# A change to a kernel

A Trainium2 kernel in Tile. Each change is traced through the code before it is run; then its result is given, and at the end why.

## The inputs

From the reference program:

~~~python
D_MODEL = 1024
BATCH = 1
SEQ = 512
DEPTH = 2
CHUNK = 64
N_A_LAYERS = DEPTH // 2
N_B_LAYERS = DEPTH - N_A_LAYERS
HEAD_DIM = 64
N_MIX_HEADS = (3 * D_MODEL // 4) // HEAD_DIM
D_MIX = N_MIX_HEADS * HEAD_DIM
N_MEM_HEADS = 4
D_MEMQ = D_MODEL - D_MIX
N_MEM = 256
LORA_W = 64
LORA_A = 64
LORA_V = 32
LORA_G = 128
LN_X_EPS = 64e-5
RMS_EPS = 1e-6
LEFT_CHUNKS = 8
BAND = (LEFT_CHUNKS + 1) * CHUNK
PAD_LEN = LEFT_CHUNKS * CHUNK
REL_CLIP = 256
REL_TABLE = CHUNK + REL_CLIP
D_FF = 256 * ((8 * D_MODEL // 3 + 255) // 256)
CONV_W = 3
kernel_name = 'hybrid_rwkv7_chunkattn_yoco_mem'
~~~

The reference program's inputs, by name, type and shape:

~~~text
x: float32 [1, 512, 1024]
mem: float32 [1, 256, 1024]
mem_norm: float32 [1024]
ln1: float32 [2, 1024]
ln2: float32 [2, 1024]
w_out: float32 [2, 1024, 1024]
w_mem_kv: float32 [2, 1024, 512]
ffn_in: float32 [2, 1024, 5632]
ffn_conv: float32 [2, 3, 2816]
ffn_conv_b: float32 [2, 2816]
ffn_out: float32 [2, 2816, 1024]
a_w_in: float32 [1, 1024, 2560]
a_mu_rkv: float32 [1, 3, 768]
a_mu_x: float32 [1, 3, 1024]
a_w0: float32 [1, 768]
a_w1: float32 [1, 1024, 64]
a_w2: float32 [1, 64, 768]
a_a0: float32 [1, 768]
a_a1: float32 [1, 1024, 64]
a_a2: float32 [1, 64, 768]
a_g1: float32 [1, 1024, 128]
a_g2: float32 [1, 128, 768]
a_k_k: float32 [1, 768]
a_k_a: float32 [1, 768]
a_r_k: float32 [1, 12, 64]
a_lnx_w: float32 [1, 768]
a_lnx_b: float32 [1, 768]
a_mu_v: float32 [0, 1024]
a_v0: float32 [0, 768]
a_v1: float32 [0, 1024, 32]
a_v2: float32 [0, 32, 768]
ln_kv: float32 [1024]
w_kv: float32 [1024, 1536]
b_w_in: float32 [1, 1024, 1024]
b_rel: float32 [1, 12, 320]
ln_f: float32 [1024]
~~~

## The kernel

This version passes the check below. Parts that the changes do not touch are left out, as marked.

~~~python
import math
from contextlib import ExitStack
import numpy as np
import concourse.bass as bass
import concourse.tile as tile
from concourse import mybir
from concourse._compat import with_exitstack
F32 = mybir.dt.float32
F32R = mybir.dt.float32r
AF = mybir.ActivationFunctionType
ALU = mybir.AluOpType
AX = mybir.AxisListType
I32 = mybir.dt.int32
PSUM = bass.MemoryType.PSUM
P = 128
S = 512
# ... lines 17 to 19 left out
NMEM = 256
# ... lines 21 to 43 left out
_CST = [("ident", 128), ("ones_d", 2), ("blk1", 128), ("blkc", 128), ("hs1", 2), ("hsm", 2),
        ("m1", 128), ("i64", 64), ("x0", 128)]
# ... lines 46 to 51 left out
def _constants():
# ... lines 53 to 58 left out
    same = (i[:, None] // 64) == (i[None, :] // 64)
    put("ident", np.eye(P, dtype=f))
# ... lines 61 to 69 left out
    put("i64", (s == t).astype(f))
# ... lines 71 to 73 left out
def weave(gens, tc=None):
    live = [[g[0], float(g[1]), 0.0, 0.0, g[2] if len(g) > 2 else 0, None] for g in gens]
    now = 0.0
    while live:
# ... lines 78 to 93 left out
        cost, wait = y if isinstance(y, tuple) else (y, 0)
        now += cost
        e[2] += cost
        e[3] = now + wait
W_AT = {"whi": 0, "wlo": 32}
# ... lines 99 to 101 left out
def trunk_kernel(ctx, tc, A, out):
    nc = tc.nc
    PE, V, SC, GP = nc.tensor, nc.vector, nc.scalar, nc.gpsimd
    cp = ctx.enter_context(tc.tile_pool(name="cp", bufs=1))
# ... lines 106 to 108 left out
    def wtile(name, dt=F32R, tag=None, at=None, slot=None):
        if name in turns:
# ... lines 111 to 115 left out
            at = W_AT[name] if at is None else at
        else:
            at = at or 0
        t = wp.tile([P, 1056], dt, name=name, tag=tag or name, bufs=1 if name in turns else 2)
        return t[:, at:at + 1024]
    banks = {}
    def open_banks(stack, **n):
        for k, b in n.items():
            banks[k] = stack.enter_context(tc.tile_pool(name="ps" + k, bufs=b, space=PSUM))
    open_banks(ctx, D=2)
    cst = cp.tile([P, NCST], F32, name="cst")
    vec = cp.tile([P, NVEC + 28], F32, name="vec")[:, :NVEC]
    r1h = cp.tile([P, KD, S], F32R, name="r1h", tag="r1h")
    r1l = cp.tile([P, KD, S], F32R, name="r1l", tag="r1l")
    acc = cp.tile([P, S], F32, name="acc")
    rho = cp.tile([P, S], F32, name="rho")
    rc = cp.tile([P, 12], F32, name="rc")[:, :4]
    def C(name, lo=0, n=None):
        o, w = COFF[name]
        return cst[:, o + lo:o + lo + (w if n is None else n)]
# ... lines 136 to 139 left out
    def ps_s(shape=(P, S)):
        return banks["S"].tile(list(shape), F32, name="pss", tag="pss")
# ... lines 142 to 145 left out
    def ups():
        return ps_s((P, 8, 64))
    def open_tmp(stack, n):
        banks["tmp"] = stack.enter_context(tc.tile_pool(name="ep", bufs=n))
# ... lines 150 to 153 left out
    def split_w(raw, n, src=None, pin=lambda i: i, first=False, hold=False, at=None):
        hi = wtile("whi", at=at)
        lo = wtile("wlo", at=at)
        high = lambda: pin(SC.copy(hi[:, :n], raw))
        def low():
            if src is not None:
                pin(SC.activation(lo[:, :n], raw, AF.Copy, scale=-1.0))
                GP.dma_start(lo[:, :n], src, accum_op=ALU.add)
# ... lines 162 to 169 left out
    def raw_w(src, n=1024):
        raw = wtile("wraw", F32)
        raw_at[0] = nc.sync.dma_start(raw[:, :n], src)
        return raw[:, :n]
    def load_w(src, n=1024, lo=None, at=None):
        return split_w(raw_w(src, n), n, src if (lo_on[0] if lo is None else lo) else None, at=at)
    def mm3(ps, wh, wl, ah, al, start, stop):
        PE.matmul(ps, wh, ah, start=start, stop=False)
        PE.matmul(ps, wh, al, start=False, stop=False)
        PE.matmul(ps, wl, ah, start=False, stop=stop)
# ... lines 180 to 184 left out
    def dense(ps, units, act, order=None, start=True, stop=True):
        ks = [(w, j, k) for w, kk in units for j, k in enumerate(kk)]
        if order is not None:
            ks = [next(q for q in ks if q[2] == k) for k in order]
        for n, ((wh, wl), j, k) in enumerate(ks):
# ... lines 190 to 193 left out
        for n, ((wh, wl), j, k) in enumerate(ks):
            dense_at[0] = PE.matmul(ps, wl[:, j * P:(j + 1) * P], act(k)[0], start=False,
                                    stop=stop and n == len(ks) - 1)
            if n % 2 or n == len(ks) - 1:
# ... lines 198 to 203 left out
    def split_to(h_, l_, src):
        SC.copy(h_, src)
        V.tensor_tensor(l_, src, h_, op=ALU.subtract)
# ... lines 207 to 219 left out
    def rsqrt_steps(pool, a, n):
# ... lines 221 to 223 left out
        for _ in range(3):
# ... lines 225 to 228 left out
    def norm_tile(src, m, gain, h_, l_):
        if gain is not None and m == KD - 1:
            scaled_split(src, m, gain, h_, l_)
        sq = acc if m == 0 else tmp()
        SC.activation(sq[:], src, AF.Square)
        if m:
            V.tensor_tensor(acc[:], acc[:], sq[:], op=ALU.add)
        if gain is not None and m < KD - 1:
            scaled_split(src, m, gain, h_, l_)
    def scaled_split(src, m, gain, h_, l_):
        return (SC.activation(h_[:, m], src, AF.Copy, scale=Vc(gain, m)),
                V.scalar_tensor_tensor(l_[:, m], src, Vc(gain, m), h_[:, m], op0=ALU.mult, op1=ALU.subtract))
    norm_at = [None]
    na, nr = (cp.tile([P, 8], F32, name=n_) for n_ in ("na", "nr"))
    def norm_steps(acc_, rho_, n=4, rc_=None, tied=False, apart=False, into=(None, None), root=None):
        if tied:
            yield 0, 3000
        ps = ps_s()
        with behind_dense() if tied else ExitStack():
            for t in range(n):
                PE.matmul(ps[:, 2 * t:2 * t + 2], acc_[:, t * P:(t + 1) * P], C("ones_d"), start=True, stop=True)
        a = into[0] or cp.tile([P, 8], F32, name="rha", tag="rha")
        V.tensor_scalar(a[:, :n], ps[:, 0:2 * n:2], RMS_EPS, None, op0=ALU.add)
        r = root(cp, a[:, :n], n) if root else rsqrt_small(cp, a[:, :n], n, into[1])
        if rc_ is not None:
            V.tensor_copy(rc_[:, :n], r[:, :n])
        yield n * 220, 4000
        bc = tmp()
        norm_at[0] = V.tensor_copy(bc[:, :n * P].rearrange("p (t c) -> p t c", c=P), r[:, :n].unsqueeze(2).to_broadcast([P, n, P]))
        if apart:
            yield 0
        pt = ps_s()
        for t in range(n):
            PE.transpose(pt[:, t * P:(t + 1) * P], bc[:, t * P:(t + 1) * P], C("ident"))
        SC.copy(rho_, pt[:, :n * P])
# ... lines 264 to 279 stand in the diff
                    qt = q2 * 2 + qq
                    SC.activation(pp_[:, qq * 256:(qq + 1) * 256], ps[:, qq * 256:(qq + 1) * 256], AF.Exp,
                          bias=st[:, qt:qt + 1], accum_out=st[:, 4 + qt:5 + qt])
                V.reciprocal(st[:, 8 + q2 * 2:10 + q2 * 2], st[:, 4 + q2 * 2:6 + q2 * 2])
                for qq in range(2):
                    qt = q2 * 2 + qq
# ... lines 286 to 299 stand in the diff
                for hh in range(2):
                    hs = slice(hh * 64, hh * 64 + 64)
                    PE.matmul(pso[hs, :], vm[l][:, kt, (f * 2 + hh) * 64:(f * 2 + hh + 1) * 64], pts[f, hh, kt],
# ... lines 303 to 320 stand in the diff
            ps = ps_d()
            pre.append((w, ps))
            yield from dense(ps[:], [(w, K8)], act, order=order, stop=False)
    def out_proj(l, act, taken, xT, order, pre=(), done=()):
        for m in range(KD):
            if m < len(pre):
                w, ps = pre[m]
                run(dense(ps[:], [(w, K8)], act, order=[k for k in order if k not in done], start=False))
            else:
                w = load_w(A["w_out"][l, m])
# ... lines 331 to 335 left out
    def ffn(l, hp, U, T, new_x, xT, after=None, tokens=None):
# ... lines 337 to 342 left out
        def prod(ps, w, x, late=False):
            (wh, wl), o, *ol = w
            ol = ol[0] if ol else o
            for ks in ((0, 1, 2), (3,)) if late else (range(4),):
                for k in ks:
                    for n in range(2):
                        PE.matmul(ps, wh[:, o + k * P:o + k * P + P], x[k][n], start=k == n == 0, stop=False)
                for k in ks:
# ... lines 351 to 354 left out
        h1, h2 = slice(0, 256), slice(256, 512)
        G1, S2, G2, V2, S3, S1, V1 = range(7)
        S4 = V1
        class Seven:
# ... lines 359 to 368 left out
            def rest_apart(self):
                self.lows = [tmp(F32R) for _ in range(2)]
                for n, low in enumerate(self.lows):
                    SC.activation(low[:], self.raw[:, G2 + n], AF.Copy, scale=-1.0)
                    GP.dma_start(low[:], self.second[:, n], accum_op=ALU.add)
            def rest(self):
                self.low = wtile("wlv", tag="wraw", at=W_NARROW)
                keep(SC.activation(self.low[:], self.pair(G2), AF.Copy, scale=-1.0))
                GP.dma_start(self.low[:].rearrange("p (a s) -> p a s", a=2), self.second, accum_op=ALU.add)
            def rest1(self):
                self.slot = 1 + self.j % 2
                self.low1 = wtile("wlo", at=W_NARROW, slot=self.slot)
# ... lines 381 to 396 left out
            def high(self, what, n=1024):
                hi = wtile("whi", at=W_NARROW)
                keep(SC.copy(hi[:, :n], self.pair(what) if n > S else self.raw[:, what]))
                return hi
            def lower(self, what, hi, n=1024):
                lo = wtile("wlo", at=W_NARROW, slot={S3: 0, S4: self.slot, G1: self.slot}[what])
# ... lines 403 to 425 left out
            def frame(self, prev2, prev, nxt, norm=None, ending=None):
# ... lines 427 to 429 left out
                f1, f2, f3, self.f4 = (ps_f() for _ in range(4))
# ... lines 431 to 502 left out
        def ending():
            j = NFF - 1
            last7 = made[j - 1]
            src = A["ffn_in"][l, j]
            made[j - 2].end2()
            wg = split_w(raw_w(src[0]), 1024, src[0], keep, True, True)
# ... lines 509 to 521 left out
            wv_raw = raw_w(src[1])
# ... lines 523 to 544 left out
        BLOCK = {"g1": 0, "v1": 1, "g2": 2, "v2": 3}
        def fetch(raw, *names, add=False):
            for name in names:
                src = A["ffn_out7"][l, BLOCK[name]].rearrange("p (k s) -> p k s", k=7)
                for k in range(0, 7, 2):
                    ks = slice(k, min(k + 2, 7))
                    if add:
                        GP.dma_start(raw[:, ks], src[:, ks], accum_op=ALU.add)
                    else:
                        nc.sync.dma_start(raw[:, ks], src[:, ks])
# ... lines 555 to 557 left out
        def two_parts(hl, src, pin=lambda i: i):
# ... lines 559 to 573 left out
        def rows(pss, act, k0, ch, first, last):
            hi, lo, n = ch
            for t, ps in pss:
                ts = slice(t * P, t * P + P)
                for i in range(n):
                    for a in act:
                        PE.matmul(ps[:], a[:, k0 + i, ts], hi[:, i * S:i * S + S],
                                  start=bool(first) and (first is True or t in first) and a is act[0] and i == 0, stop=False)
            for t, ps in pss:
                ts = slice(t * P, t * P + P)
                for i in range(n):
                    PE.matmul(ps[:], act[0][:, k0 + i, ts], lo[:, i * S:i * S + S], start=False, stop=bool(last) and t in last and i == n - 1)
        def seventh(pss, raw, act, first=True, last=True, read=None, side=()):
            pss, side = list(enumerate(pss)), iter(side)
# ... lines 588 to 598 left out
        def plain(pss, half, cs, new, ends=(), order=(0, 1, 2, 3), side=(), at=None):
# ... lines 600 to 607 left out
        def out_by_seven():
# ... lines 609 to 613 left out
            two = range(2)
# ... lines 615 to 622 left out
            at = []
# ... lines 624 to 664 left out
            turn = lambda th, mh, t: lambda _: after.turn(th, mh, blk, (t,))
# ... lines 666 to 688 left out
            plain(pe + pc, 1, range(4), (0, 1, 2, 3), (2, 3), (2, 3, 0, 1), side(1, 1) if tokens else [id, *side(1, 0), lambda _: after.post((0, 1, 2, 3), slice(0, S))])
            for t in two:
                closed(1, t, 1, pc[t])
            if tokens:
                tokens.out(1, two, blk)
            def read(t):
# ... lines 695 to 697 left out
                else:
                    if t:
                        after.meanwhile()
                    after.turn(0, 1, blk, (t,))
            seventh(pe, rs, operand(sl), first=False, read=read,
                    side=() if tokens else [id, after.load, *side(1, 1), lambda _: after.post((4, 5, 6, 7), h2)])
# ... lines 704 to 758 left out
    top, bot = slice(0, 64), slice(64, 128)
    HS = (top, bot)
    actx = ExitStack()
    open_banks(actx, S=4, L=2)
    open_tmp(actx, 6)
    lp = actx.enter_context(tc.tile_pool(name="lp", bufs=1))
    kmT0 = lp.tile([P, 2, NMEM], F32, name="kmT0")
# ... lines 766 to 782 left out
    def kt_(name, shape=(P, S), bufs=None, dt=F32):
        if bufs is None:
            return kp.tile(list(shape), dt, name=name, tag=name)
        return kp.tile(list(shape), dt, name=name, tag=name, bufs=bufs)
# ... lines 787 to 795 left out
    xs = [Tt3[:, 0:2].rearrange("p m c t -> p m (c t)"),
          kt_("MQ", (P, 8, 128))[:].rearrange("p a b -> p (a b)").rearrange("p (m s) -> p m s", m=2)]
    xs += [flat(kt_("AR", (P, NCH, 2, 64), bufs=2), 2) for _ in range(2)]
    lraw = wtile("wraw", F32)
    for m in range(KD):
        nc.sync.dma_start(xs[m // 2][:, m % 2], A["xT"][:, m])
        if m in (0, 2):
            u = slice(m * 256, m * 256 + 512)
# ... lines 804 to 811 left out
    for _ in range(6):
# ... lines 813 to 817 left out
    mh, ml = (flat(kt_("ML", (P, 2, NCH, 192), bufs=2), 12)[:, 0:8].bitcast(F32R) for _ in range(2))
    macc = kt_("W", (P, 8, 64))[:].rearrange("p c t -> p (c t)")
    mrc = lp.tile([P, 4], F32, name="mrc")
    def lora_split(idx, raw, parts=1):
        hi, lo = zip(*((wtile("whi"), wtile("wlo"))
                       for _ in range(2)))
        held.update((n_, (turns[n_] + 1 + i_) % 3) for n_ in turns for i_ in range(2))
        mraw = flat(kt_("KB", (P, NCH, 3, 64), bufs=2), 1)[:, 0, 0:1024]
# ... lines 826 to 828 left out
        for k in range(0, 8, n):
            s = slice(k * P, (k + n) * P)
# ... lines 831 to 846 left out
    with tc.issue_after(last_x[0].ins), tc.issue_after(last_x[1].ins):
# ... lines 848 to 854 left out
        V.tensor_copy(blk1[:], C("blk1"))
# ... lines 856 to 864 left out
        for X in Xs:
            V.tensor_copy(X[:, :, 0], C("x0").rearrange("p (m i) -> p m i", i=16)[:, :, 0])
    for t_ in Tts:
        for h in range(2):
            GP.memset(t_[h * 64 + 32:h * 64 + 64, :, 0:32], 0.0)
    def lora_pair(idx, w, wm):
        pa, pb = ps_l(), ps_l()
        two = dense(pa[:], [(w, K8)], hact), dense(pb[:], [(wm, K8)], hact)
        for n in (0, 0, 1, 1) + (0, 1) * 6 + (0,) * 4 + (1,) * 4 if idx == 0 else (0,) * 12 + (1,) * 12:
            yield next(two[n])
# ... lines 875 to 890 left out
    def mem_kv():
        norm = norm_steps(macc[:, :NMEM], macc[:, NMEM:], 2, mrc, True, False, (None, None), rsqrt_steps)
        yield next(norm)
        yield next(norm)[0]
        for l in range(2):
            km, vm_ = (kmT0, vm0) if l == 0 else (tmp(F32, (P, 2, 256)) for _ in range(2))
            for f in range(2):
                w = load_w(A["w_memk"][l, f])
                ps = ps_l()
                yield from dense(ps[:, :NMEM], [(w, K8)], pair_of(mh, ml))
                yield from norm
                V.tensor_tensor(km[:, f], ps[:, :NMEM], macc[:, NMEM:], op=ALU.mult)
            ps = [ps_l(), ps_l()]
            for u in range(2):
                wh, wl = load_w(A["w_memv"][l, u])
                for j in range(4):
                    k = u * 4 + j
                    for t in range(2):
                        ws = slice(j * 256, (j + 1) * 256)
                        ts = slice(t * P, (t + 1) * P)
                        pt = ps[t][:, :256]
                        PE.matmul(pt, mh[:, k, ts], wh[:, ws], start=k == 0, stop=False)
                        PE.matmul(pt, ml[:, k, ts], wh[:, ws], start=False, stop=False)
                        PE.matmul(pt, mh[:, k, ts], wl[:, ws], start=False, stop=k == 7)
                    yield 650
            for t in range(2):
                SC.activation(vm_[:, t], ps[t][:, :256], AF.Copy, scale=mrc[:, t:t + 1])
            if l:
                nc.sync.dma_start(kv1[0], km)
                nc.sync.dma_start(kv1[1], vm_)
    MEMKV_COST = 2 * (16 * 648 + 8 * 650) + 600
# ... lines 922 to 927 stand in the diff
            for t in range(4):
                PE.matmul(ps[:, 2 * t:2 * t + 2], sq[:, t * P:(t + 1) * P], C(sel), start=True, stop=True)
        a = kt_("hra", (P, 8), bufs=2)
        fix(a[:], ps[:, 0:8])
        r = rsqrt_steps(kp, a[:], 8)
        yield 700, 3000
        bc = tmp()
        V.tensor_copy(bc[:].rearrange("p (g c) -> p g c", c=64), r[:].unsqueeze(2).to_broadcast([P, 8, 64]))
        pt = bank()
        for t in range(4):
            PE.transpose(pt[:, t * P:(t + 1) * P], bc[:, t * P:(t + 1) * P], C("ident"))
        yield pt
    rsc = lp.tile([P, 3], F32, name="rsc")
    for n_, v_ in enumerate((RS_B / 2, RS_D / 2, LN_X_EPS)):
        GP.memset(rsc[:, n_:n_ + 1], v_)
    def head_wide(src, fix, bank, tied=False):
        sq, hi, lo = tmp(), tmp(F32R), tmp(F32R)
        SC.activation(sq[:], src, AF.Square)
        split_to(hi[:], lo[:], sq[:])
        ps = bank()
# ... lines 948 to 961 left out
    U = [(c, h, HS[h], HS[1 - h]) for c in range(NCH) for h in range(2)]
    MC = 16 * 80
    d2s = [dp.tile([2, 8, 2, 4, NCH, 32], F32, name="d2" + "ab"[n_], tag="d2" + "ab"[n_]) for n_ in range(2)]
    def prepare(i, T):
# ... lines 966 to 968 left out
        wa = kt_("wa", (P, 2, P))
        for h in range(2):
            nc.sync.dma_start(wa[HS[h]], A["wa2"][i].rearrange("p (a f) -> p a f", a=2))
        wah = kt_("wah", (P, 2, P), dt=F32R)
        wal = kt_("wal", (P, 2, P), dt=F32R)
        split_to(wah[:], wal[:], wa[:])
        pz = ps_s()
        pa = ps_s()
# ... lines 977 to 984 left out
        th = kt_("a")
        SC.activation(th[:], pa[:], AF.Tanh, scale=0.5, bias=aw0h[:, i:i + 1])
        def proj(j, nm, nxt):
# ... lines 988 to 991 left out
            yield from dense(ps[:], [(w, K8)], hact)
            p_ = tmp()
            V.tensor_tensor(p_[:], ps[:], rho[:], op=ALU.mult)
            d = kt_("v", bufs=2) if nm == "v" else kt_("krv", bufs=2)
# ... lines 996 to 998 left out
        dE = kt_("dE", (P, NCH), bufs=3)
        Ei = kt_("Ei")
        KB = kt_("KB", (P, NCH, 3, 64), bufs=2)
        AR = kt_("AR", (P, NCH, 2, 64), bufs=2)
        Tt = Tts[i % 3]
        bon = kt_("bon", bufs=3)
        kn = kt_("kn")
        kh = kt_("kh")
# ... lines 1007 to 1013 left out
        def keys():
            k = T["k"]
            SC.activation(kn[:], k[:], AF.Copy, scale=kneg[:, i:i + 1])
            if i in WIDE_K:
                hr = head_wide(kn[:], lambda o, p: V.tensor_scalar(o, p, 1e-24, None, op0=ALU.max), ps_s, i < NPAIR - 1)
            else:
                sq = tmp()
                SC.activation(sq[:], kn[:], AF.Square)
                hr = head_rsqrt(sq, "hs1", lambda o, p: V.tensor_scalar(o, p, 1e-24, None, op0=ALU.max), ps_s, i < NPAIR - 1)
# ... lines 1023 to 1037 left out
            Lc = kt_("Lc", (P, NCH, 32), bufs=2)
            d1 = dp.tile([2, 4, NCH, 16, 16], F32, name="d1", tag="d1", bufs=2)
            for u in range(4):
                rw = slice(u * 32, u * 32 + 32)
# ... lines 1042 to 1045 left out
            T["scores"] = pe, SC.copy(KB[:, :, 2, :], KB[:, :, 0, :])
            Lr = kt_("Lr", (P, 16, 16))
# ... lines 1048 to 1051 left out
            X, X0 = Xs[i % 2], C("x0").rearrange("p (m i) -> p m i", i=16)
            for q in range(15):
                k, n = q // 2 + 1, 15 - q
                L1 = Lr[:, q + 1:, q:q + 1]
                if q == 0:
                    u = kt_("Xu", (P, 120))
# ... lines 1058 to 1067 left out
                u = kt_("Xu", (P, 120))
# ... lines 1069 to 1078 left out
            Tc = kt_("Tc", (P, NCH, 32))
# ... lines 1080 to 1083 left out
        def bonus():
# ... lines 1085 to 1091 left out
            pb = ps_s()
# ... lines 1093 to 1098 left out
        at = {1: decay(), n0: kk, n0 + 3: kk, n0 + 6: kk, n0 + 8: bo}
        for n, y in enumerate(chain(proj(1, "k", 0), proj(0, "r", 2), proj(2, "v", None))):
            yield y
            if n + 1 in at:
                y = next(at[n + 1])
# ... lines 1104 to 1110 left out
    def front(i, T, nxt=None):
        v, KB, AR, Tt, Lc, Tc = c3(T["v"][:]), T["KB"], T["AR"], T["Tt"], T["Lc"], T["Tc"]
        ML = kt_("ML", (P, 2, NCH, 192), bufs=2)
        for c4 in range(2):
            ps = [ps_s((P, 4, 128)) for _ in range(2)]
            for c in range(4):
                cc = c4 * 4 + c
                for h in range(2):
                    PE.matmul(ps[h][:, c], KB[HS[h], cc, 1 - h:3 - h].rearrange("p s t -> p (s t)"),
                              AR[HS[h], cc].rearrange("p s t -> p (s t)"), start=True, stop=True)
            for h in range(2):
                V.tensor_tensor(ML[:, h, c4 * 4:c4 * 4 + 4, 0:128], ps[h][:],
                                C("m1").unsqueeze(1).to_broadcast([P, 4, 128]), op=ALU.mult)
            yield 1000
        Rq = kt_("Rq", (P, 8, 64), bufs=2)
        SC.copy(Rq[:], AR[:, :, 1, :])
        VT = kt_("VT", (P, 3, NCH, 64), bufs=2)
        def rows_kb():
            ps = [ups(), ups()]
            for c in range(8):
                for h in range(2):
                    PE.transpose(ps[h][:, c], KB[HS[h], c, 1 - h:3 - h].rearrange("p s t -> p (s t)"),
                                 cst[HS[h], I64:I64 + 64])
            for h in range(2):
                SC.copy(ML[:, h, :, 128:192], ps[h][:])
        def rows_av():
            ps = [ups(), ups()]
            for c in range(8):
                for h in range(2):
                    PE.matmul(ps[h][HS[h], c], AR[HS[h], c, 0], cst[HS[h], I64:I64 + 64], start=True, stop=True)
                for h in range(2):
                    PE.matmul(ps[h][HS[1 - h], c], v[HS[h], c], C("blkc", h * 64, 64)[HS[h]], start=True, stop=True)
# ... lines 1143 to 1148 left out
        if nxt is not None:
            yield lambda: "scores" in nxt
        else:
            yield 0, 9000
        def tied():
            order = ExitStack()
            for ins in (dense_at[0],) if nxt is None else (nxt["keys"], *nxt["scores"]):
                order.enter_context(tc.issue_after(ins.ins))
            return order
        Tn = kt_("Tn", (P, NCH, 32))
# ... lines 1159 to 1162 left out
        ps = ps_s((P, 8, 16))
        for c2 in range(0, 8, 2):
            with tied():
                for c in (c2, c2 + 1):
                    for u in range(4):
                        rw = slice(u * 32, u * 32 + 32)
# ... lines 1169 to 1172 left out
        Y = kt_("Y", (P, NCH, 16))
        with tied():
            SC.copy(Y[:], ps[:])
            for u in range(4):
                rw = slice(u * 32, u * 32 + 32)
# ... lines 1178 to 1181 left out
        ps = ps_s((P, 8, 16))
        for c in range(8):
            for u in range(4):
                rw = slice(u * 32, u * 32 + 16)
# ... lines 1186 to 1188 left out
        for u in range(4):
            rw = slice(u * 32, u * 32 + 16)
# ... lines 1191 to 1194 left out
    def own_tiles():
        return (kt_("W", (P, 8, 64)), kt_("MQ", (P, 8, 128)), kt_("X", (P, 8, 32)), kt_("Tl", (P, NCH, 32)),
                kt_("g2h", (P, P), dt=F32R), kt_("g2l", (P, P), dt=F32R), ps_l)
    def other_tiles():
        ar = kt_("AR", (P, NCH, 2, 64), bufs=2)[:].rearrange("p c s t -> p (c s t)")
        part = lambda o, n: ar[:, o:o + 8 * n].rearrange("p (c t) -> p c t", c=8)
        mq = kt_("KB", (P, NCH, 3, 64), bufs=2)[:].rearrange("p c s t -> p (c s t)")[:, 0:1024]
        mq = mq.rearrange("p (c t) -> p c t", c=8)
        g = kt_("Lr", (P, 2, P), dt=F32R)
        return part(0, 64), mq, part(512, 32), part(768, 32), g[:, 0], g[:, 1], ps_d
    def back(i, T, dst, tiles=own_tiles, go=None):
        Rq, dE, bon, ML, VT, Tt = (T[n] for n in ("Rq", "dE", "bon", "ML", "VT", "Tt"))
        W, MQ, X5, Tl, g2h, g2l, bank = tiles()
        for lo in (slice(0, 32), slice(64, 96)):
            V.transpose(Tl[lo], Tt[lo, :, 0:32])
        ps = ups()
        for c, h, ap, vp in U:
            lo, hi_ = slice(h * 64, h * 64 + 32), slice(h * 64 + 32, h * 64 + 64)
            PE.matmul(ps[hi_, c, 0:32], ML[lo, h, c, 32:64], Tl[lo, c], start=True, stop=True,
                      tile_position=(h * 64, h * 64 + 32))
        for h in range(2):
            hi_ = slice(h * 64 + 32, h * 64 + 64)
            SC.copy(X5[hi_], ps[hi_, :, 0:32])
        yield 650
        ps = ups()
# ... lines 1220 to 1223 left out
        ps = ups()
        for c, h, ap, vp in U:
            lo, hi_ = slice(h * 64, h * 64 + 32), slice(h * 64 + 32, h * 64 + 64)
            PE.matmul(ps[lo, c, 0:32], X5[hi_, c], Tt[hi_, c, 32:64], start=True, stop=True,
                      tile_position=(h * 64 + 32, h * 64))
        for h in range(2):
            lo = slice(h * 64, h * 64 + 32)
            SC.copy(Tt[lo, :, 32:64], ps[lo, :, 0:32])
        yield 650, 400
        for c4 in (slice(0, 4), slice(4, 8)):
            ps = ps_s((P, 4, 2, 64))
            for c in range(c4.start, c4.stop):
                for h in range(2):
                    PE.matmul(ps[HS[h], c % 4], Tt[HS[h], c], VT[HS[h], h:3:2 - h, c], start=True, stop=True)
            SC.copy(W[:, c4], ps[:, :, 0])
            for h in range(2):
                SC.copy(VT[HS[h], h, c4], ps[HS[h], :, 1])
# ... lines 1241 to 1243 left out
        for c4 in (slice(0, 4), slice(4, 8)):
            ps = ps_s((P, 4, 128))
            for c in range(c4.start, c4.stop):
                for h in range(2):
                    PE.matmul(ps[HS[h], c % 4], W[HS[h], c], ML[HS[h], h, c, 64:192], start=True, stop=True)
            V.tensor_tensor(MQ[:, c4, 64:128], ps[:, :, 64:128], C("i64").unsqueeze(1).to_broadcast([P, 4, 64]), op=ALU.add)
# ... lines 1250 to 1261 left out
        for c in range(8):
            for h in range(2):
                PE.matmul(psy[HS[h], c], VT[:, h, c], ML[:, h, c, 64:128], start=c == 0, stop=False)
        yield 1700
        for c in range(8):
            if 0 < c < 7:
                for h in range(2):
                    PE.matmul(psc[HS[h], c], MQ[HS[h], c, 64:128], St[HS[h], c], start=True, stop=True)
                V.scalar_tensor_tensor(St[:, c + 1], psc[:, c], dE[:, c:c + 1], G[:, c], op0=ALU.mult, op1=ALU.add)
                yield 150
            if c:
                for h in range(2):
                    PE.matmul(psy[HS[h], c], St[HS[h], c], MQ[HS[h], c, 0:64], start=False, stop=c == 7)
# ... lines 1275 to 1278 left out
        if i in WIDE_Y:
            hr = head_wide(yc[:], lambda o, p: SC.activation(o, p, AF.Identity, scale=1 / 64, bias=rsc[:, 2:3]), ps_s)
# ... lines 1281 to 1286 left out
        if i not in WIDE_Y:
            hr = head_rsqrt(sq, "hsm", lambda o, p: V.tensor_scalar(o, p, LN_X_EPS, None, op0=ALU.add), ps_s)
# ... lines 1289 to 1297 left out
        dst(i, yc, pg)
# ... lines 1299 to 1307 left out
    def q_mem(src, act, qm):
        for f in range(2):
            w = load_w(src(f))
            ps = ps_d()
            yield from dense(ps[:], [(w, K8)], act)
            V.scalar_tensor_tensor(qm[f], ps[:], 0.125, rho[:], op0=ALU.mult, op1=ALU.mult)
    def dst_mem(f, pso):
        SC.copy(r1h[:, 6 + f], pso[:])
        V.tensor_tensor(r1l[:, 6 + f], pso[:], r1h[:, 6 + f], op=ALU.subtract)
    def flush_mix():
        for m in range(4):
            t_ = tmp()
            with tc.issue_after(Ts[NPAIR - 1]["sent"].ins):
                nc.sync.dma_start(t_[:], mixd[m])
            split_to(r1h[:, m], r1l[:, m], t_[:])
            yield 1
    def chain(*gs_):
        for g in gs_:
            yield from g
    def lora_one():
        with tc.issue_after(norm_at[0].ins):
            *_, lw_ = lora_split(1, lora_load(1))
        yield from lora_pair(1, *lw_)
        held.clear()
    lora0 = lora_pair(0, *lw)
    for _ in range(20):
        next(lora0)
    Ts = [{} for _ in range(NPAIR)]
# ... lines 1336 to 1342 left out
    for _ in range(5):
        next(first)
    memT = [flat(kt_("AR", (P, NCH, 2, 64), bufs=2), 4) for _ in range(2)]
    for u in range(2):
        nc.sync.dma_start(memT[u], A["memT"][:, 4 * u:4 * u + 4])
    with tc.issue_after(norm_at[0].ins):
        for m in range(KD):
            sq = macc[:, :NMEM] if m == 0 else tmp()[:, :NMEM]
            SC.activation(sq, memT[m // 4][:, m % 4], AF.Square)
            if m:
                V.tensor_tensor(macc[:, :NMEM], macc[:, :NMEM], sq, op=ALU.add)
        for m in range(KD):
            src = memT[m // 4][:, m % 4]
            SC.activation(mh[:, m], src, AF.Copy, scale=Vc("mem_norm", m))
            V.scalar_tensor_tensor(ml[:, m], src, Vc("mem_norm", m), mh[:, m], op0=ALU.mult, op1=ALU.subtract)
# ... lines 1358 to 1361 left out
    weave([(first, .981 * PREP_COST), (chain(lora_one(), mem_kv()), 16 * 648 + MEMKV_COST)])
    act1 = hact
    pre = []
    lo_on[0] = 1
    for st_ in range(NPAIR - 1):
        gens = [(front(st_, Ts[st_], Ts[st_ + 1]), 1.069 * FRONT_COST), (prepare(st_ + 1, Ts[st_ + 1]), .971 * PREP_COST)]
        if st_ > 0:
            gens.insert(0, (back(st_ - 1, Ts[st_ - 1], dst_mix), 1.003 * BACK_COST))
        weave(gens, tc)
    qmA = [kt_("kn")[:], kt_("kh")[:]]
# ... lines 1372 to 1381 stand in the diff
    def told(g, n):
        yield from g
        over.add(n)
    def ahead():
        yield lambda: "mem" in over and "state" in Ts[NPAIR - 1]
        yield from out_ahead(0, act1, AHEAD, 2, pre)
    AHEAD = [0, 1, 2, 3, 4, 6, 7]
    a_, b_ = NPAIR - 2, NPAIR - 1
    weave([(told(back(a_, Ts[a_], dst_mix), "back"), 1.5 * BACK_COST),
# ... lines 1391 to 1397 stand in the diff
    mid = ctx.enter_context(tc.tile_pool(name="mid", bufs=1))
    xT = mid.tile([P, KD, S], F32, name="xT")
    def new_r(i, r, dt):
        return (cp, mid)[r - 1].tile([P, KD, S], dt, name=f"r{r}" + "hl"[i], tag=f"r{r}" + "hl"[i])
    r2h, r2l = (new_r(i, 2, F32R) for i in range(2))
    for m in range(0, KD, 2):
        nc.sync.dma_start(xT[:, m:m + 2], A["xT"][:, m:m + 2])
    act2 = pair_of(r2h, r2l)
    fctx = ExitStack()
    open_banks(fctx, S=2, F=4)
# ... lines 1408 to 1411 left out
    class Back:
        def __init__(self):
            self.open = {}
        def turn(self, th, mh, blk, ts=(0, 1)):
            if 0 in ts:
                self.open[th, mh] = [ps_s((P, 2, 2, P)) for _ in range(2)]
            pss = self.open[th, mh]
            for t in ts:
                for i in range(4):
                    PE.transpose(pss[i // 2][:, i % 2, t], blk(th, t, mh)[:, i * P:i * P + P], C("ident"))
            if 1 in ts:
                for n in range(2):
                    x_ = xT[:, mh * 4 + n * 2:mh * 4 + n * 2 + 2, th * 256:th * 256 + 256]
                    V.tensor_tensor(x_, x_, pss[n][:].rearrange("p m t c -> p m (t c)"), op=ALU.add)
        def load(self, _):
            self.first = [load_w(A["wB"][i]) for i in range(2)]
        def meanwhile(self):
            self.pq = [ps_d() for _ in range(2)]
# ... lines 1430 to 1432 left out
        def post(self, ms, ts):
            for gain, (h_, l_) in (("ln1_1", (r2h, r2l)), (None, (None, None)), ("ln_kv", self.kv)):
                for m in ms:
                    x_ = xT[:, m, ts]
                    if gain:
                        SC.activation(h_[:, m, ts], x_, AF.Copy, scale=Vc(gain, m))
                        V.scalar_tensor_tensor(l_[:, m, ts], x_, Vc(gain, m), h_[:, m, ts], op0=ALU.mult, op1=ALU.subtract)
                        continue
                    sq = acc if m == 0 else tmp()
                    SC.activation(sq[:, ts], x_, AF.Square)
                    if m:
                        V.tensor_tensor(acc[:, ts], acc[:, ts], sq[:, ts], op=ALU.add)
# ... lines 1445 to 1452 left out
    with ExitStack() as bctx:
        open_banks(bctx, S=6)
        open_tmp(bctx, 4)
        bp = bctx.enter_context(tc.tile_pool(name="bp", bufs=1))
        ap_ = bctx.enter_context(tc.tile_pool(name="ap", bufs=2))
# ... lines 1458 to 1462 left out
        def put_aside(m, src):
            t_ = tmp()
            SC.copy(t_[:], src)
            nc.sync.dma_start(mixb[m], t_[:])
        def take_back(*ms):
            for m in ms:
                yield lambda: (m if m < 4 else f"m{m - 6}") in done
                t_ = tmp()
                nc.sync.dma_start(t_[:], mixb[m])
                split_to(r2h[:, m], r2l[:, m], t_[:])
                yield 1
        done = set()
        LAG = 3
        UNITS = [0, 1, "m0", "m1", 2, 3, 4, 5]
        def after_unit(i, n):
            at = UNITS.index(i) - n
            return lambda: at < 0 or UNITS[at] in done
        def q_proj(i, T, unit=None):
# ... lines 1481 to 1483 left out
            yield from dense(ps[:], [(w, K8)], act2)
            q_split(ps, T)
        def q_split(ps, T):
            q = tmp()
            V.scalar_tensor_tensor(q[:], ps[:], 0.125, rho[:], op0=ALU.mult, op1=ALU.mult)
            qs = ap_.tile([P, 2, S], F32R, name="qs", tag="qs", bufs=3)
            for h in range(2):
                SC.copy(qs[HS[h], h], q[HS[h]])
                V.tensor_tensor(qs[HS[1 - h], h], q[HS[h]], qs[HS[h], h], op=ALU.subtract)
            T["q"] = qs
        def k_proj(i, T, ps=None):
            yield after_unit(i, 2)
            if ps is None:
                w = load_w(A["w_kvk"][i])
                ps = ps_d()
                yield from dense(ps[:], [(w, K8)], act1)
            k_ = tmp()
            V.tensor_tensor(k_[:], ps[:], rho[:], op=ALU.mult)
            ks = ap_.tile([P, 2, S], F32R, name="ks", tag="ks")
            kl = ap_.tile([P, 2, S], F32R, name="kl", tag="kl")
            for h in range(2):
                SC.copy(ks[HS[h], h], k_[HS[h]])
                SC.copy(ks[HS[1 - h], h], k_[HS[h]])
                for rows_ in HS:
                    V.tensor_tensor(kl[rows_, h], k_[HS[h]], ks[HS[h], h], op=ALU.subtract)
            T["k"] = ks, kl
        vS = {}
        def v_proj(g, wv=None):
            yield lambda: g < 2 or 2 * g - 3 in done
            vS[g] = ap_.tile([P, 4, 256], F32, name="vS", tag="vS")
            wv = wv or [load_w(A["w_kvv"][g, u], at=W_NARROW) for u in range(2)]
            for t2 in range(2):
                pp_ = ps_d() if g else ps_s()
                for t in (2 * t2, 2 * t2 + 1):
                    pt = pp_[:, (t % 2) * 256:(t % 2) * 256 + 256]
                    ts = slice(t * P, (t + 1) * P)
                    for k in range(8):
                        wh, wl = wv[k // 4]
                        ws = slice((k % 4) * 256, (k % 4 + 1) * 256)
                        PE.matmul(pt, r1h[:, k, ts], wh[:, ws], start=k == 0, stop=False)
                        PE.matmul(pt, r1l[:, k, ts], wh[:, ws], start=False, stop=False)
                        PE.matmul(pt, r1h[:, k, ts], wl[:, ws], start=False, stop=k == 7)
                        yield 324
                    SC.activation(vS[g][:, t], pt, AF.Copy, scale=rc[:, t:t + 1])
        def attention(i, T):
            yield lambda: "k" in T and i // 2 in vS
            qs, (ks, kl) = T["q"], T["k"]
            big = [ap_.tile([P, S], F32, name="big", tag="big", bufs=3) for hh in range(2)]
            for hh in range(2):
                nc.sync.dma_start(big[hh], A["rel"][i][:, hh])
                GP.memset(big[hh][0:64, 448:512], -1e30)
            pts = [ap_.tile([P, 4, S], F32, name="ptT", tag="ptT", bufs=3) for hh in range(2)]
            sbs = {}
            def rows(hh, qt):
                n = (qt + 1) * P
                st = ap_.tile([P, 4], F32, name="st", tag="st", bufs=6)
                ps = ps_s()
                qc = slice(qt * P, (qt + 1) * P)
                PE.matmul(ps[:, :n], qs[:, hh, qc], ks[:, hh, :n], start=True, stop=False)
                PE.matmul(ps[:, :n], qs[:, hh, qc], kl[:, hh, :n], start=False, stop=True)
                yield n * 0.94
                sb = sbs[hh, qt] = ap_.tile([P, S], F32, name="sb", tag="sb", bufs=4)
                V.tensor_tensor_reduce(sb[:, :n], ps[:, :n], big[hh][:, S - n:S], -1.0, 3e38,
                                       op0=ALU.add, op1=ALU.min, accum_out=st[:, 0:1])
# ... lines 1548 to 1567 stand in the diff
                    PE.matmul(pso[HS[hh], kt * P:], vS[i // 2][:, kt, (i % 2 * 2 + hh) * 64:(i % 2 * 2 + hh + 1) * 64],
                              pts[hh][:, kt, kt * P:], start=kt == 0, stop=kt == 3)
            yield 2300
            done.add(i)
            if i < 4:
                put_aside(i, pso[:])
            else:
                SC.copy(r2h[:, i], pso[:])
                V.tensor_tensor(r2l[:, i], pso[:], r2h[:, i], op=ALU.subtract)
        ATT_COST = 2 * 1280 * 1.7 + 2300
        Tb = [{} for _ in range(NPAIR)]
# ... lines 1579 to 1582 left out
        wk, pk = load_w(A["w_kvk"][0]), ps_s()
# ... lines 1584 to 1586 left out
        run(dense(pq[1][:], [(first[1], K8)], act2, order=K8[4:8], start=False))
        next(norm)
        run(dense(pk[:], [(wk, K8)], act1, order=K8[4:8], start=False))
        wv = [load_w(A["w_kvv"][0, u], at=W_NARROW) for u in range(2)]
        run(norm)
        for i in range(2):
            q_split(pq[i], Tb[i])
        run(chain(k_proj(0, Tb[0], pk), v_proj(0, wv)))
        ptB = {}
        def pt_tile(f, hh, kt):
# ... lines 1597 to 1602 stand in the diff
            yield after_unit(f"m{f}", 2)
            ks = ap_.tile([P, 2, S], F32R, name="ks", tag="ks")
            kl = ap_.tile([P, 2, S], F32R, name="kl", tag="kl")
            for h in range(2):
                SC.copy(ks[HS[h], h, :NMEM], kmT1[HS[h], f])
                SC.copy(ks[HS[1 - h], h, :NMEM], kmT1[HS[h], f])
# ... lines 1609 to 1625 stand in the diff
               (chain(k_proj(1, Tb[1]), mem_qk(0), mem_qk(1), v_proj(1), *qk(2), *qk(3), v_proj(2), q_proj(4, Tb[4]),
                      q_proj(5, Tb[5]), take_back(0, 1), k_proj(4, Tb[4]), take_back(2, 6, 7), k_proj(5, Tb[5]),
                      take_back(3),
                      out_ahead(1, act2, [0, 1, 2, 6, 7, 3], 2, pre)),
                1.05 * (5 * 16 * 648 + 2 * 32 * 324 + 12 * 648))])
    outs = out.rearrange("(t p d) -> t p d", t=4, p=P)
    with ExitStack() as fctx:
        open_banks(fctx, S=2, F=4)
        open_tmp(fctx, 6)
        hp = fctx.enter_context(tc.tile_pool(name="hpB", bufs=1))
        class Tokens:
            def __init__(self):
                self.ss = cp.tile([P, 8], F32, name="ss")
# ... lines 1639 to 1641 left out
            def rest(self, t, mh, o, op):
                ps = ps_s()
                for i in range(4):
                    PE.transpose(ps[:, i * P:i * P + P], xT[:, mh * 4 + i, t * P:t * P + P], C("ident"))
# ... lines 1646 to 1656 left out
            def out(self, th, ts, blk):
                ss, n = self.ss, len(ts)
                for t in ts:
                    self.square(th, t, 1, blk)
                o_ = 2 * th + ts[0]
                a = cp.tile([P, 8], F32, name="fa", tag="fa")
                V.scalar_tensor_tensor(a[:, :n], ss[:, o_:o_ + n], RMS_EPS, ss[:, 4 + o_:4 + o_ + n], op0=ALU.add, op1=ALU.add)
                r_ = rsqrt_small(cp, a[:, :n], n)
                for t in ts:
                    rt, o, o2 = r_[:, t - ts[0]:t - ts[0] + 1], blk(th, t, 0), blk(th, t, 1)
# ... lines 1667 to 1683 left out
def layout(i):
    g = {k: np.asarray(v) for k, v in i.items()}
    A = {}
    A["xT"] = np.ascontiguousarray(g["x"][0].T.reshape(KD, P, S).transpose(1, 0, 2))
    A["memT"] = np.ascontiguousarray(g["mem"][0].T.reshape(KD, P, NMEM).transpose(1, 0, 2))
# ... lines 1689 to 1693 left out
    for l in range(2):
        v[f"ln1_{l}"] = g["ln1"][l]
        v[f"ln2_{l}"] = g["ln2"][l]
        for j in range(3):
            v[f"cw{j}_{l}"] = g["ffn_conv"][l, j]
        v[f"cb_{l}"] = g["ffn_conv_b"][l]
    A["vec"] = np.ascontiguousarray(np.concatenate([_cols(v[n]) for n, _ in _VEC], axis=1))
# ... lines 1701 to 1719 left out
    for l in range(2):
        w = g["ffn_out"][l].reshape(NFF, P, 2, S)
        tiles = lambda ks, h: w[list(ks), :, h].transpose(1, 0, 2).reshape(P, -1)
# ... lines 1723 to 1733 left out
def kernel(**inputs):
    import concourse.bacc as _bacc
    import concourse.tile as _tile
    from concourse import mybir as _mybir
    from concourse.bass_utils import run_bass_kernel_spmd as _run
    A = layout(inputs)
    nc = _bacc.Bacc("TRN2", target_bir_lowering=False, num_devices=1)
    arrays, aps = {}, {}
    for name, a in A.items():
# ... lines 1743 to 1750 left out
~~~

## The check

Each version is built for the chip and then run in the instruction-level simulator with its race detector on. The run must end, and the outputs must be finite and agree with the reference within bounds. A version can fail by a data race, a semaphore race, a deadlock, NaN or inf, wrong values, a read of memory that it has not written, or a refusal by the build. The simulator fills memory that was never written with NaN and refuses most reads of bytes that still belong to an earlier tile. Tile gives a tile its slot at its first write; tiles of one tag take their slots in the order in which the code first writes them, while other ready work may be reordered; a deadlock over slots is found when the kernel is built. The race detector takes semaphore waits and drains, with what follows from them, as order. Queue order serves between TensorE's matmuls and transposes, except in the row-tile case below; on another engine it does not order a compute instruction's write after an earlier compute instruction's read, whatever the distance. It also counts as data races, when nothing orders them, two engines on one PSUM bank and 32-partition quadrant, reads included; two matmuls from different row tiles of one tiling mode into one bank and quadrant; and two Pool instructions in which different Q7 cores both read or both write the same 16 partitions, the cores being counted from each operand's start partition. A wait on an engine's compute instruction covers its earlier compute instructions. Most reads of SBUF or PSUM bytes last written under another tensor's name are refused, padding included.

## Change 1, to the kernel above

~~~diff
--- before.py
+++ after.py
@@ -264,16 +264,26 @@
         yield n * 110
     def norm_rho(*args):
         run(norm_steps(*args))
-    def mem_attention(l, score, cost, dst, pr_tile, pt_tile):
+    def turned(ps, at, src, of):
+        for i in range(2):
+            PE.transpose(ps[i][:, at:at + 64], src[i * 64:i * 64 + 64, of:of + P], C("i64")[i * 64:i * 64 + 64])
+    def mem_attention(l, score, cost, dst, pr_tile, pt_tile, pt_copy):
         prs, pts = {}, {}
-        def rows(f, hh):
-            st = cp.tile([P, 16], F32, name="mst", tag="mst", bufs=2)
-            for q2 in range(2):
+        def scores(f, hhs, q2):
+            ps = {hh: ps_s() for hh in hhs}
+            for qq in range(2):
+                score({hh: ps[hh][:, qq * 256:(qq + 1) * 256] for hh in hhs}, f,
+                      slice((q2 * 2 + qq) * P, (q2 * 2 + qq + 1) * P))
+            return ps
+        def rows(f, hhs):
+            sts = {hh: cp.tile([P, 16], F32, name="mst", tag="mst", bufs=2) for hh in hhs}
+            for q2, hh in [(q2, hh) for q2 in range(2) for hh in hhs]:
                 pp_ = prs[f, hh, q2] = pr_tile(hh, q2)
-                ps = ps_s()
-                for qq in range(2):
-                    score(ps[:, qq * 256:(qq + 1) * 256], f, hh, slice((q2 * 2 + qq) * P, (q2 * 2 + qq + 1) * P))
-                yield cost
+                st = sts[hh]
+                if hh == hhs[0]:
+                    pss = scores(f, hhs, q2)
+                    yield cost * len(hhs)
+                ps = pss[hh]
                 V.tensor_reduce(st[:, q2 * 2:q2 * 2 + 2], ps[:].rearrange("p (a b) -> p a b", a=2),
                                 axis=AX.X, op=ALU.max, negate=True)
                 for qq in range(2):
@@ -286,14 +296,16 @@
                     V.tensor_scalar(pp_[:, qq * 256:(qq + 1) * 256], pp_[:, qq * 256:(qq + 1) * 256],
                                     st[:, 8 + qt:9 + qt], None, op0=ALU.mult)
         def turn(f, hh):
+            ps = [ps_s() for _ in range(2)]
             for kt in range(2):
-                ps = ps_s()
                 for qt in range(4):
-                    o = (qt % 2) * 256 + kt * P
-                    PE.transpose(ps[:, qt * P:(qt + 1) * P], prs[f, hh, qt // 2][:, o:o + P], C("ident"))
-                yield 430
-                t_ = pts[f, hh, kt] = pt_tile(f, hh, kt)
-                SC.copy(t_, ps[:])
+                    turned(ps, (kt * 4 + qt) * 64, prs[f, hh, qt // 2], (qt % 2) * 256 + kt * P)
+                yield 270
+            ts = [pt_tile(f, hh, kt) for kt in range(2)]
+            for kt in range(2):
+                pts[f, hh, kt] = ts[kt]
+            for i in range(2):
+                pt_copy(f, hh, i, ps[i][:].rearrange("p (k q c) -> p k q c", k=2, c=64))
         def values(f):
             pso = ps_s()
             for kt in range(2):
@@ -303,18 +315,26 @@
                               start=kt == 0, stop=kt == 1)
             yield 1720
             dst(f, pso)
-        for f in range(2):
-            for hh in range(2):
-                yield from rows(f, hh)
-                n = f * 2 + hh
-                if n > 0:
-                    yield from turn((n - 1) // 2, (n - 1) % 2)
-                if n == 2:
+        if l == 0:
+            for f in range(2):
+                yield from rows(f, (0, 1))
+                if f:
                     yield from values(0)
-        yield from turn(1, 1)
+                yield from turn(f, 0)
+                yield from turn(f, 1)
+        else:
+            for f in range(2):
+                for hh in range(2):
+                    yield from rows(f, (hh,))
+                    n = f * 2 + hh
+                    if n > 0:
+                        yield from turn((n - 1) // 2, (n - 1) % 2)
+                    if n == 2:
+                        yield from values(0)
+            yield from turn(1, 1)
         yield from values(1)
     def mem_cost(score):
-        return 2 * (2 * (2 * score + 2 * 430) + 1720)
+        return 2 * (2 * (2 * score + 2 * 270) + 1720)
     def out_ahead(l, act, order, n, pre):
         for m in range(n):
             w = load_w(A["w_out"][l, m])
@@ -922,6 +942,7 @@
     def c3(ap):
         return ap.rearrange("p (c t) -> p c t", c=NCH)
     I64 = COFF["i64"][0]
+    QUADS = ((0, 0), (1, 1), (0, 1), (1, 0))
     def head_rsqrt(sq, sel, fix, bank, tied=False):
         ps = bank()
         with behind_dense() if tied else ExitStack():
@@ -1372,10 +1393,14 @@
     spare = flat(kt_("KB", (P, NCH, 3, 64), bufs=2), 3)
     ptA = [spare[:, 0], spare[:, 1], spare[:, 2], E[:].rearrange("p c t -> p (c t)")[:, :S]]
     prA = [kt_("a"), kt_("Ei")]
-    def score_a(ps, f, hh, qc):
-        PE.matmul(ps, qmA[f][HS[hh], qc], kmT0[HS[hh], f], start=True, stop=True)
-    mA = mem_attention(0, score_a, 860, dst_mem, lambda hh, q2: prA[q2] if hh else kt_("krv", bufs=2),
-                       lambda f, hh, kt: ptA[hh * 2 + kt])
+    def score_a(ps, f, qc):
+        for hh, n in QUADS:
+            PE.matmul(ps[hh][HS[n]], qmA[f][HS[hh], qc.start + n * 64:qc.start + n * 64 + 64], kmT0[HS[hh], f], start=True, stop=True)
+    def pt_copy_a(f, hh, i, half):
+        for kt in range(2):
+            SC.copy(ptA[hh * 2 + kt].rearrange("p (q c) -> p q c", c=P)[:, :, i * 64:i * 64 + 64], half[:, kt])
+    mA = mem_attention(0, score_a, 450, dst_mem, lambda hh, q2: prA[q2] if hh else kt_("krv", bufs=2),
+                       lambda f, hh, kt: ptA[hh * 2 + kt], pt_copy_a)
     over = set()
     def later(ns):
         yield 0, ns
@@ -1391,7 +1416,7 @@
            (chain(front(b_, Ts[b_]), later(6000), back(b_, Ts[b_], dst_mix, other_tiles, lambda: "back" in over)),
             1.5 * (FRONT_COST + BACK_COST)),
            (told(chain(q_mem(lambda f: A["wA"][18 + f], hact, qmA), flush_mix(), mA), "mem"),
-            16 * 648 + mem_cost(860)),
+            16 * 648 + mem_cost(450)),
            (ahead(), 14 * 648)], tc)
     lo_on[0] = 0
     actx.close()
@@ -1548,20 +1573,23 @@
                 SC.activation(sb[:, :n], sb[:, :n], AF.Exp, scale=-1.0, bias=st[:, 0:1], accum_out=st[:, 1:2])
                 V.reciprocal(st[:, 2:3], st[:, 1:2])
                 V.tensor_scalar(sb[:, :n], sb[:, :n], st[:, 2:3], None, op0=ALU.mult)
-            def turn(hh, qt):
-                n = (qt + 1) * P
-                pst_ = ps_s()
-                for kt in range(qt + 1):
-                    PE.transpose(pst_[:, kt * P:(kt + 1) * P], sbs[hh, qt][:, kt * P:(kt + 1) * P], C("ident"))
-                yield n * 0.85
-                SC.copy(pts[hh][:, 0:qt + 1, qt * P:(qt + 1) * P], pst_[:, :n].rearrange("p (a b) -> p a b", b=P))
-            us = [(hh, qt) for qt in range(4) for hh in range(2)]
-            for n, u in enumerate(us):
-                yield from rows(*u)
-                if n >= LAG:
-                    yield from turn(*us[n - LAG])
-            for u in us[-LAG:]:
-                yield from turn(*u)
+            def turn(qt):
+                n = qt + 1
+                ps = [ps_s() for _ in range(2)]
+                for hh in range(2):
+                    for kt in range(n):
+                        turned(ps, (hh * n + kt) * 64, sbs[hh, qt], kt * P)
+                    yield n * 68
+                for hh in range(2):
+                    for i in range(2):
+                        SC.copy(pts[hh][:, 0:n, qt * P + i * 64:qt * P + i * 64 + 64],
+                                ps[i][:, hh * n * 64:(hh + 1) * n * 64].rearrange("p (k c) -> p k c", c=64))
+            for qt in range(4):
+                yield from rows(0, qt)
+                yield from rows(1, qt)
+                if qt:
+                    yield from turn(qt - 1)
+            yield from turn(3)
             pso = ps_s()
             for kt in range(4):
                 for hh in range(2):
@@ -1597,6 +1625,9 @@
             if f not in ptB:
                 ptB[f] = ap_.tile([P, 4, S], F32, name="ptT", tag="ptT", bufs=3)
             return ptB[f][:, hh * 2 + kt]
+        def pt_copy(f, hh, i, half):
+            to = ptB[f][:, hh * 2:hh * 2 + 2].rearrange("p k (q c) -> p k q c", c=P)
+            SC.copy(to[:, :, :, i * 64:i * 64 + 64], half)
         Tm = [{}, {}]
         def mem_qk(f):
             yield from q_proj(6 + f, Tm[f], f"m{f}")
@@ -1609,17 +1640,18 @@
                 for rows_ in HS:
                     V.tensor_tensor(kl[rows_, h, :NMEM], kmT1[HS[h], f], ks[HS[h], h, :NMEM], op=ALU.subtract)
             Tm[f]["k"] = ks, kl
-        def score_b(ps, f, hh, qc):
+        def score_b(pss, f, qc):
             ks, kl = Tm[f]["k"]
-            PE.matmul(ps, Tm[f]["q"][:, hh, qc], ks[:, hh, :NMEM], start=True, stop=False)
-            PE.matmul(ps, Tm[f]["q"][:, hh, qc], kl[:, hh, :NMEM], start=False, stop=True)
+            for hh, ps in pss.items():
+                PE.matmul(ps, Tm[f]["q"][:, hh, qc], ks[:, hh, :NMEM], start=True, stop=False)
+                PE.matmul(ps, Tm[f]["q"][:, hh, qc], kl[:, hh, :NMEM], start=False, stop=True)
         def dst_memb(f, pso):
             put_aside(6 + f, pso[:])
             done.add(f"m{f}")
         def wait_for(c):
             yield c
         memB = mem_attention(1, score_b, 430, dst_memb,
-                             lambda hh, q2: ap_.tile([P, S], F32, name="sb", tag="sb", bufs=4), pt_tile)
+                             lambda hh, q2: ap_.tile([P, S], F32, name="sb", tag="sb", bufs=4), pt_tile, pt_copy)
         pre = []
         att = [attention(i, Tb[i]) for i in range(NPAIR)]
         weave([(chain(*att[:2], wait_for(lambda: "k" in Tm[1]), memB, *att[2:]), NPAIR * ATT_COST + mem_cost(430)),
~~~

### Trace

1. Hunks in order.
 - Hunk 1 adds `turned` (64-row transposes into two PSUM tiles). It makes `rows` work over a tuple of heads, with `scores` taking one `ps_s` tile per head, tag `mst` (bufs 2).
 - Hunk 2 rewrites `turn`: two `ps_s` tiles, copies handed to `pt_copy`.
 - Hunk 3 gives l == 0 a new order and changes `mem_cost`.
 - Hunk 4 adds `QUADS`.
 - Hunk 5 gives `score_a` 64x64 tiles and adds `pt_copy_a`; it uses `ptA`, `prA`, tag `krv`.
 - Hunk 6 alters a cost only.
 - Hunk 7 rewrites the layer-B `turn(qt)` and its loop; it uses tags `sb` (4) and `ptT` (3), and S banks (6).
 - Hunks 8 and 9 add `pt_copy`, make `score_b` take a dict, and pass the new argument.

2. `turned` shapes. `PE.transpose(ps[i][:, at:at + 64], src[i * 64:i * 64 + 64, of:of + P], C("i64")[...])`: the input is [64,128], so the output is [128,64], with a moving identity of [64,64] on the same partitions. Does `i64` hold an identity in its lower half too? `put("i64", (s == t)...)` has its index lines left out, but `rows_kb` transposes with `cst[HS[h], I64:I64 + 64]` for h = 1, in this same operand form and fp32. The operands are legal and start at 0 or 64.

3. Row tiles. The Trainium skill's PSUM page says writes from different row tiles into one bank and quadrant collide. i=0 (rows 0-63) always goes to `ps[0]` and i=1 to `ps[1]`. These are two live tiles, hence two banks. A slot's earlier tile was read out before reuse, and Tile makes the new writer wait for that reader. No pair shares a bank.

4. Mem `turn` indices. `at = (kt * 4 + qt) * 64`: the first is 0, a middle one (kt=1, qt=0) is 256, the last is 448, ending at 512. That fills one 2 KiB bank exactly. `rearrange("p (k q c) -> p k q c", k=2, c=64)` gives q=4. Source column `(qt % 2) * 256 + kt * P` peaks at 384, ending at 512. Partition = key inside block kt, c = query inside half i. `pt_copy_a` puts `half[:, kt]` [P,4,64] at q*128+i*64 of `ptA[hh * 2 + kt]`. i=0 and i=1 together write all 512 columns before `values` reads them. In `pt_copy`, `to[:, :, :, i*64:...]` is [P,2,4,64], as is `half`. `ptB[f]` exists because the `ts = [pt_tile(...)]` line runs first.

5. `rows` by hand, l=0. The order is (q2,hh) = (0,0),(0,1),(1,0),(1,1). `pss` is made at hh=0 and still holds for hh=1; `st = sts[hh]` is set each trip. Columns of `st` written per head: 0-1 then 2-3, and so on, with the reads in the context lines using the same `st`. Two `mst` tiles live, bufs=2; the f=1 pair is first written after the last use of the f=0 pair in code order. For l=1 `hhs=(hh,)`, one tile at a time. No slot cycle.

6. `score_a`. For (hh,n): output `ps[hh][HS[n]]` is [64,256], stationary `qmA[f][HS[hh], qc.start + n*64 : +64]` has K=64, M=64, moving `kmT0[HS[hh], f]` has 256 columns. Query n*64+j lands on partition n*64+j, as one 128-wide matmul would put it. Row tile hh writes only bank `ps[hh]`; n picks different quadrants. Could `start=True` on qq=1 hurt qq=0? It clears bits, not data, and nothing accumulates on qq=0 afterwards. Values stay right.

7. Are the probability tiles overwritten early for l=0? Head 0 takes two `krv` tiles, head 1 takes `prA[0]`, `prA[1]`. Sequence: rows(0), turn(0,0), turn(0,1), rows(1), values(0), turn(1,0), turn(1,1), values(1). The f=1 writes of `prA` follow the turn(0,1) reads, so Tile records that WAR. `ptA` is shared between f=0 and f=1, and `yield from values(0)` stands before turn(1,0). The stored f=0 weights are consumed first.

8. `spare` and `other_tiles` both take tag KB (bufs 2). `other_tiles` runs after `front(b_)`, when the last pair's KB has served. Whichever is first written earlier, two slots suffice.

9. PSUM slots in part A: S=4. The mem generator formerly held one S bank across a yield; now `rows` holds two across `yield cost * len(hhs)` and `turn` holds two across its 270 yields. Other holders: `front` in its first steps writes two tiles and reads them before yielding, and later holds one `ps_s((P, 8, 16))` tile at a time across yields; `back` mostly takes one, written and copied before a yield. `head_rsqrt` reads `ps` before its yield and hands out `pt`, used afterwards. 2+1+1 fits four, and 2+2 for `front` fits too. Would `front(b_)`'s pair meet mem's pair plus a held tile of back(a_)? `front(b_)` runs at the start, while mem first goes through `q_mem`, about 10 µs of PE work, and `flush_mix`. The tiles for `psy` and `psc` are assigned in left-out lines, so the sum cannot be fully formed; nothing printed exceeds four.

10. Layer-B `turn(qt)`. qt=0: n=1, at 0 and 64. qt=2: n=3, at up to (3+2)*64=320. qt=3: n=4, last 448, ending at 512. The copy reads `hh*n*64:(hh+1)*n*64` as [P,n,64] and writes `pts[hh][:, 0:n, qt*P+i*64:+64]`, the same shape. Every column it reads was transposed. `values` reads `pts[hh][:, kt, kt * P:]`, that is qt ≥ kt, all written. The source `sbs[hh, qt]` is read below column n*P, written by the reduce over `:n`.

11. Tag `sb`, bufs 4. After rows qt=0: 2 live; qt=1: 4; turn(0) leaves 2; qt=2: 4; turn(1) leaves 2; qt=3: 4; turn(2), turn(3) leave 0. memB: two per `rows`, with the previous head's two still live, so 4, then a turn frees two. It starts after att[1]'s `turn(3)`. Exactly four, never five. `st` has 6 slots, two needed per qt.

12. S banks in part B: six. One from `rows` or two from `turn`, plus `pso`; the projections there use `ps_d`. Ample. `ptT`: two per attention, one per f in memB; their first writes follow code order, and each earlier unit's values are issued before the third slot is exceeded.

13. Bank sharing between readers: in `rows`, VectorE's reduce feeds the ScalarE `bias=st`, so the two reads of a bank are ordered. In `turn` only ScalarE reads `ps[0]` and `ps[1]`, after the last transpose into each. Nothing simultaneous.

14. `score_b` keeps the same two matmuls per head, `start` then `stop`. Names: `turned` uses `PE` and `C` of the enclosing function, and `QUADS` is defined before `score_a`. `LAG` is merely unused.

15. Weighing. No certain fault was found. The riskiest new access is the pair of different-row transposes in `turned`, closed by `ps[i]` giving each row half its own bank. What remains is a build-time slot deadlock over the four S banks in part A, where some holders are in left-out lines. The forecast is that the version builds and agrees with the reference.

Verdict before the run: it passes the check (chance of passing: 80 in 100).

### Result

The version passed the check. It also gave the right result on a Trainium2 chip.

## Why change 1 passed

A near version failed with a data race:

~~~text
PsumBankConflict: PSUM bank conflict (core 0): PE WRITE(pss_4490) and the earlier PE WRITE(pss_4490) both use PSUM bank 3, partitions 0-31, and nothing orders them: the earlier instruction is PE instruction #2451 and engine PE is only synchronized with PE instructions through #2444. PSUM collision: two Tensor Engine matmuls from different row tiles (stationary operands at SBUF partitions 0 and 64, tiling mode 64x128) write the same PSUM bank quadrant (partitions 0-127 and 0-127) without ordering. The PE array runs different row tiles of one tiling mode concurrently; on trn2 this is NRT error 1004 (PSUM_COLLISION) at 4 or more fp32 columns per matmul and silently wrong sums at 1-2 columns.
[cut]
~~~

From that version to this one (the hunks that bear on the fault; 2 others are left out):

~~~diff
--- before.py
+++ after.py
@@ -265,10 +265,8 @@
     def norm_rho(*args):
         run(norm_steps(*args))
-    def turned(two):
-        for s in range(2):
-            for n, (o, at, src, of) in enumerate(two):
-                i = s ^ n
-                PE.transpose(o[:, at + i * 64:at + i * 64 + 64], src[i * 64:i * 64 + 64, of:of + P], C("i64")[i * 64:i * 64 + 64])
-    def mem_attention(l, score, cost, dst, pr_tile, pt_tile):
+    def turned(ps, at, src, of):
+        for i in range(2):
+            PE.transpose(ps[i][:, at:at + 64], src[i * 64:i * 64 + 64, of:of + P], C("i64")[i * 64:i * 64 + 64])
+    def mem_attention(l, score, cost, dst, pr_tile, pt_tile, pt_copy):
         prs, pts = {}, {}
         def scores(f, hhs, q2):
@@ -300,11 +298,13 @@
         def turn(f, hh):
             ps = [ps_s() for _ in range(2)]
-            for qt in range(4):
-                turned([(ps[kt], qt * P, prs[f, hh, qt // 2], (qt % 2) * 256 + kt * P) for kt in range(2)])
-                if qt % 2:
-                    yield 270
             for kt in range(2):
-                t_ = pts[f, hh, kt] = pt_tile(f, hh, kt)
-                SC.copy(t_, ps[kt][:])
+                for qt in range(4):
+                    turned(ps, (kt * 4 + qt) * 64, prs[f, hh, qt // 2], (qt % 2) * 256 + kt * P)
+                yield 270
+            ts = [pt_tile(f, hh, kt) for kt in range(2)]
+            for kt in range(2):
+                pts[f, hh, kt] = ts[kt]
+            for i in range(2):
+                pt_copy(f, hh, i, ps[i][:].rearrange("p (k q c) -> p k q c", k=2, c=64))
         def values(f):
             pso = ps_s()
@@ -1397,6 +1397,9 @@
         for hh, n in QUADS:
             PE.matmul(ps[hh][HS[n]], qmA[f][HS[hh], qc.start + n * 64:qc.start + n * 64 + 64], kmT0[HS[hh], f], start=True, stop=True)
+    def pt_copy_a(f, hh, i, half):
+        for kt in range(2):
+            SC.copy(ptA[hh * 2 + kt].rearrange("p (q c) -> p q c", c=P)[:, :, i * 64:i * 64 + 64], half[:, kt])
     mA = mem_attention(0, score_a, 450, dst_mem, lambda hh, q2: prA[q2] if hh else kt_("krv", bufs=2),
-                       lambda f, hh, kt: ptA[hh * 2 + kt])
+                       lambda f, hh, kt: ptA[hh * 2 + kt], pt_copy_a)
     over = set()
     def later(ns):
@@ -1572,12 +1575,14 @@
                 V.tensor_scalar(sb[:, :n], sb[:, :n], st[:, 2:3], None, op0=ALU.mult)
             def turn(qt):
-                n = (qt + 1) * P
+                n = qt + 1
                 ps = [ps_s() for _ in range(2)]
-                for kt in range(qt + 1):
-                    turned([(ps[hh], kt * P, sbs[hh, qt], kt * P) for hh in range(2)])
-                    if kt % 2 or kt == qt:
-                        yield 270 if kt % 2 else 135
                 for hh in range(2):
-                    SC.copy(pts[hh][:, 0:qt + 1, qt * P:(qt + 1) * P], ps[hh][:, :n].rearrange("p (a b) -> p a b", b=P))
+                    for kt in range(n):
+                        turned(ps, (hh * n + kt) * 64, sbs[hh, qt], kt * P)
+                    yield n * 68
+                for hh in range(2):
+                    for i in range(2):
+                        SC.copy(pts[hh][:, 0:n, qt * P + i * 64:qt * P + i * 64 + 64],
+                                ps[i][:, hh * n * 64:(hh + 1) * n * 64].rearrange("p (k c) -> p k c", c=64))
             for qt in range(4):
                 yield from rows(0, qt)
@@ -1621,4 +1626,7 @@
                 ptB[f] = ap_.tile([P, 4, S], F32, name="ptT", tag="ptT", bufs=3)
             return ptB[f][:, hh * 2 + kt]
+        def pt_copy(f, hh, i, half):
+            to = ptB[f][:, hh * 2:hh * 2 + 2].rearrange("p k (q c) -> p k q c", c=P)
+            SC.copy(to[:, :, :, i * 64:i * 64 + 64], half)
         Tm = [{}, {}]
         def mem_qk(f):
~~~

The easiest place to break is `turned`, which transposes each source in two 64-row halves. The halves start at SBUF partitions 0 and 64, so they are different row tiles, and each writes all 128 PSUM partitions. The rule, from the message and the skill's PSUM and TensorE pages, is that different row tiles of one tiling mode must not write one bank and quadrant unordered, since TensorE runs them concurrently and queue order does not serve there.

Here `PE.transpose(ps[i][:, at:at + 64], ...)` gives row half `i` its own tile `ps[i]`, hence its own bank. The near version wrote `o[:, at + i * 64:at + i * 64 + 64]`. At s=0 half 0 went to the first tile, at s=1 half 1 went to that same tile, in disjoint columns but the same bank. Its message names one tile, `pss_4490`, stationary operands at partitions 0 and 64, and tiling mode 64x128. That is the shape of these transposes; which `turn` issued them is not printed.

The new split by half moves interleaving to the copies. `pt_copy_a`, `pt_copy` and the layer-B `SC.copy` place 64 columns at `i * 64` inside each 128-column block, so values stay right. `score_a` also uses both row tiles, but head `hh` writes only `ps[hh]`, while `HS[n]` changes only the column tile.

The trace in hindsight. Step 3 decided it: each row half has its own bank. Step 6 closes the same hazard for `score_a`, and steps 4 and 10 recount the copies correctly (offsets up to 448, ending at 512). One attribution is false: step 10 says "`values` reads `pts[hh][:, kt, kt * P:]`"; that read is in the body of `attention`, whereas `values` belongs to `mem_attention` and reads `pts[f, hh, kt]`. Step 12 is too broad in saying that the projections there use `ps_d`: before the weave, `pk` is a `ps_s()` tile and `v_proj(0, wv)` takes `ps_s()` through `ps_d() if g else ps_s()`; the projections printed inside the weave do use `ps_d`. Step 9 left the S-bank sum unformed because the `psy` and `psc` lines are left out, and step 8 was partly a guess on KB slots; the build and the pass settle both for this version.

To carry over. When a full-height transpose or matmul is split into row halves, check that the row tiles write different PSUM banks or quadrants, or that a wait or drain orders them, since disjoint columns of one bank and quadrant do not help. Then check that the evacuating copies put the halves back in their columns.
